# A change to a kernel

A Trainium2 kernel in Tile. Each change is traced through the code before it is run; then its result is given, and at the end why.

## The inputs

From the reference program:

~~~python
D_MODEL = 1024
BATCH = 1
SEQ = 512
DEPTH = 1
CHUNK = 64
Q_BLOCK = 128
TOKEN_BLOCK = 128
EPS = 1e-6
SB_HEADS = 8
SB_HEAD_DIM = 64
SB_WIDTH = SB_HEADS * SB_HEAD_DIM
MLA_HEADS = 8
MLA_NOPE_DIM = 64
MLA_ROPE_DIM = 32
MLA_QK_DIM = MLA_NOPE_DIM + MLA_ROPE_DIM
MLA_V_DIM = 64
MLA_Q_RANK = 384
MLA_KV_RANK = 256
MLA_WIDTH = MLA_HEADS * MLA_V_DIM
ROPE_THETA = 10000.0
MIX_WIDTH = SB_WIDTH + MLA_WIDTH
IN_SPLITS = (SB_WIDTH, 2 * SB_WIDTH, 3 * SB_WIDTH,
             3 * SB_WIDTH + MLA_Q_RANK,
             3 * SB_WIDTH + MLA_Q_RANK + MLA_KV_RANK)
IN_PROJ_WIDTH = 3 * SB_WIDTH + MLA_Q_RANK + MLA_KV_RANK + MLA_ROPE_DIM
PEER_HEADS = 8
PEER_N_KEYS = 128
PEER_N_EXPERTS = PEER_N_KEYS * PEER_N_KEYS
PEER_KEY_DIM = 256
PEER_HALF_DIM = PEER_KEY_DIM // 2
PEER_TOPK = 16
kernel_name = "hybrid_stickbreak_mla_peer_block"
_drawn_inputs = setup_inputs
def setup_inputs(seed: int = 0) -> dict:
    key = jax.random.key(seed)
    ks = jax.random.split(key, 20)
    f32 = jnp.float32
    def w(k_, shape, fan_in):
        return jax.random.normal(k_, shape, f32) * (fan_in ** -0.5)
    def gain(k_, shape):
        return 1.0 + 0.02 * jax.random.normal(k_, shape, f32)
    x = jax.random.normal(ks[0], (BATCH, SEQ, D_MODEL), f32)
    offset = jax.random.randint(ks[1], (BATCH, 1), 0, 1024, dtype=jnp.int32)
    positions = (offset + jnp.arange(SEQ, dtype=jnp.int32)[None, :]).astype(jnp.int32)
    return {
        "x": x,
        "positions": positions,
        "attn_norm": gain(ks[2], (DEPTH, D_MODEL)),
        "w_in": w(ks[3], (DEPTH, D_MODEL, IN_PROJ_WIDTH), D_MODEL),
        "cq_norm": gain(ks[4], (DEPTH, MLA_Q_RANK)),
        "w_uq": w(ks[5], (DEPTH, MLA_Q_RANK, MLA_HEADS * MLA_QK_DIM), MLA_Q_RANK),
        "ckv_norm": gain(ks[6], (DEPTH, MLA_KV_RANK)),
        "w_ukv": w(ks[7], (DEPTH, MLA_KV_RANK, MLA_HEADS * (MLA_NOPE_DIM + MLA_V_DIM)), MLA_KV_RANK),
        "q_norm": gain(ks[8], (DEPTH, MLA_QK_DIM)),
        "k_norm": gain(ks[9], (DEPTH, MLA_QK_DIM)),
        "sb_out_norm": gain(ks[10], (DEPTH, SB_WIDTH)),
        "mla_out_norm": gain(ks[11], (DEPTH, MLA_WIDTH)),
        "w_o": w(ks[12], (DEPTH, MIX_WIDTH, D_MODEL), MIX_WIDTH),
        "ffn_norm": gain(ks[13], (DEPTH, D_MODEL)),
        "peer_w_q": w(ks[14], (DEPTH, D_MODEL, PEER_HEADS * PEER_KEY_DIM), D_MODEL),
        "peer_sub_keys": w(ks[15], (DEPTH, 2, PEER_HEADS, PEER_N_KEYS, PEER_HALF_DIM), PEER_HALF_DIM),
        "peer_u": w(ks[16], (DEPTH, PEER_N_EXPERTS, D_MODEL), D_MODEL),
        "peer_v": w(ks[17], (DEPTH, PEER_N_EXPERTS, D_MODEL), D_MODEL),
    }
def setup_inputs(seed=0):
    import zlib
    import numpy as np
    out = dict(_drawn_inputs(seed))
    spreads = {}
    factors = {'attn_norm': 2.757,
     'cq_norm': 5.894,
     'ckv_norm': 3.828,
     'q_norm': 5.18,
     'k_norm': 5.21,
     'sb_out_norm': 5.402,
     'mla_out_norm': 5.436,
     'ffn_norm': 8.0,
     'peer_w_q': 5.32,
     'peer_sub_keys': 5.305,
     'peer_u': 5.844,
     'peer_v': 5.285}
    for name, (base, spread) in spreads.items():
        noise = np.random.default_rng([zlib.crc32(name.encode()), seed]).standard_normal(out[name].shape)
        drawn = base * np.exp(spread * noise) if base else spread * noise
        out[name] = __import__('jax').numpy.asarray(drawn.astype(out[name].dtype))
    for name, factor in factors.items():
        out[name] = (out[name] * factor).astype(out[name].dtype)
    return out
~~~

## The kernel

This version passes the check below. Parts that the changes do not touch are left out, as marked.

~~~python
import math
from contextlib import ExitStack
import numpy as np
import concourse.bacc as _bacc
import concourse.bass as bass
import concourse.tile as tile
from concourse import mybir
from concourse._compat import with_exitstack
from concourse.bass_utils import run_bass_kernel_spmd
F32 = mybir.dt.float32
F32R = mybir.dt.float32r
BF16 = mybir.dt.bfloat16
F16 = mybir.dt.float16
I32 = mybir.dt.int32
U32 = mybir.dt.uint32
AF = mybir.ActivationFunctionType
OP = mybir.AluOpType
AX = mybir.AxisListType
PS = bass.MemoryType.PSUM
P = 128
S = 512
D = 1024
KD = D // P
H = 8
NB = S // P
EPS = 1e-6
BIG = 1.0e30
NEG = -3.0e38
NKEY = 128
TOPK = 16
SLOTS = H * TOPK
TD = 384
GB = TD // P
GRP = 4
NG = NKEY // GRP
TB = 32
NTB = TD // TB
EQ = 8
LOC = {0: (0, 0), 1: (1, 0), 3: (1, 384), 2: (2, 0)}
BANKS = {"po": "o", "pl": "o", "pt": "t", "pm": "t", "y0": "x", "y1": "x", "y2": "x", "x0": "x", "x1": "x", "x2": "x"}
NBUF = {"o": 1, "t": 2, "x": 2}
CHUNKS = ((0, 512, (0,)), (1, 512, (1, 3)), (2, 256, (2,)))
LAG = 3
AHEAD = 100
GAHEAD = 300
MNB = 1
WB = 4
NW = 3
NR = 3
BEFORE = 76
STASH = 72
SCB = 4
EM0 = "ss0 lh0".split()
EM = "lm0 ss0 lh1 lo-1 sw0 lw0 so0".split()
ZB = 2
ORD0 = "x0 w0 x1 x2 w1 x3 x4 x5 x6 x7 t".split()
ORD1 = "g0 h0 l0 wh0 g1 h1 wl0 l1 s0 g2 s1 h2 g3 wh1 l2 h3 s2 g4 wl1 l3 h4 s3 g5 l4 h5 s4 g6 l5 h6 s5 g7 l6 h7 s6 l7 s7".split()
POOLQ = (1, 1)
POOLU = range(0, 32)
RATE = (0.5, 1.6, 1.1, 0.95, 0.5)
SEGS = ((0, 2, 16, 0), (2, 2, 8, 32), (4, 4, 4, 48), (8, 8, 2, 64))
NCAND = 80
GSCALE = 2.0 ** 15
QS = ((0, 5), (5, 8))
TWO_PI = 2.0 * math.pi
# ... lines 66 to 68 left out
MAGIC = 12582912.0
@with_exitstack
def hybrid_block(ctx: ExitStack, tc: tile.TileContext, A, out, out2, dbg=None, stop=None):
    nc = tc.nc
    dbg = dbg or {}
    def dump(name, ap):
        if name in dbg:
            nc.sync.dma_start(dbg[name], ap)
    def pool(stack, name, bufs=1, **kw):
        return stack.enter_context(tc.tile_pool(name=name, bufs=bufs, reuse_waits="tile", **kw))
    def copy_act(o, i, scale=1.0):
        return nc.scalar.activation(o, i, AF.Copy, scale=scale)
    keep = tc.keep_in_program_order
    def split(hi, lo, src, eng=None, fixed=False):
        a = copy_act(hi, src)
        if eng is nc.gpsimd:
            n = src.shape[-1] // 2
            for k in (slice(0, n), slice(n, 2 * n)):
                eng.tensor_sub(lo[:, k], src[:, k], hi[:, k].bitcast(F32))
            return
        b = nc.vector.tensor_sub(lo, src, hi.bitcast(F32))
        if fixed:
            keep(a)
            keep(b)
    def mm3(ps, wh, wl, xh, xl, start, stop):
        nc.tensor.matmul(ps, wh, xh, start=start, stop=False)
        nc.tensor.matmul(ps, wh, xl, start=False, stop=False)
        nc.tensor.matmul(ps, wl, xh, start=False, stop=stop)
    def wloader(ws, cap, nw=2, nr=3):
        def raw_load(src, n, name):
            raw = ws.tile([P, cap], F32, name=f"{name}_r", tag="wr", bufs=nr)[:, 0:n]
            nc.sync.dma_start(raw, src)
            return raw
        def wload(src, n, m, name, eng=None, fixed=False):
            with tc.high_priority(offset=AHEAD):
                return wload_(src, n, m, name, eng, fixed)
        def wload_(src, n, m, name, eng, fixed):
            return wsplit(raw_load(src, n * m, name), n, m, name, eng, fixed)
        def wparts(n, m, name):
            return [ws.tile([P, cap], F32R, name=f"{name}_{t}", tag=f"w{t}", bufs=nw)[:, 0:n * m] for t in "hl"]
        def wsplit(raw, n, m, name, eng=None, fixed=False):
            hi, lo = wparts(n, m, name)
            split(hi, lo, raw, eng, fixed)
            return wm3d((hi, lo), m)
        def wm3d(w, m):
            return [t.rearrange("p (n m) -> p n m", m=m) for t in w]
        return wload, raw_load, wparts, wm3d
    def ssum(acc, x, k):
        if k == 0:
            nc.gpsimd.tensor_copy(acc, x)
        else:
            nc.gpsimd.tensor_add(acc, acc, x)
    def rsqrt(pl, ps, n, tag, shape, into=None, fixed=False):
        v = pl.tile(shape, F32, name=f"rv_{tag}", tag=f"rv{shape[-1]}", bufs=1)
        nc.vector.tensor_scalar(v, ps, 1.0 / n, EPS, op0=OP.mult, op1=OP.add)
        r = (into or pl).tile(shape, F32, name=f"rr_{tag}", tag=f"rr_{tag}", bufs=1)
        a = nc.scalar.activation(r, v, AF.Ln)
        if fixed:
            keep(a)
        nc.scalar.activation(r, r, AF.Exp, scale=-0.5)
        nc.vector.scalar_tensor_tensor(v, v, -0.5, r, op0=OP.mult, op1=OP.mult)
        nc.vector.tensor_mul(v, v, r)
        nc.vector.scalar_tensor_tensor(r, v, 1.5, r, op0=OP.add, op1=OP.mult)
        return r
    cp = pool(ctx, "const")
    at = ctx.enter_context(ExitStack())
    ac = pool(at, "attc")
    def const(shape, dt, name, pl=ac):
        return pl.tile(shape, dt, name=name)
    gains = const([P, 31], F32, "gains", cp)
    g_attn, g_ffn = gains[:, 0:8], gains[:, 8:16]
    g_cq, g_ckv = gains[:, 16:19], gains[:, 19:21]
    g_sb, g_mla = gains[:, 21:25], gains[:, 25:29]
    g_q, g_k = gains[0:96, 29:30], gains[0:96, 30:31]
    ident = const([P, P], F32, "ident", cp)
    identb = const([P, P], BF16, "identb")
    ones = const([P, P], F32, "ones", cp)
    ntri = const([P, P], F32R, "ntri")
    causal = const([P, P], BF16, "causal")
    nones = const([P, P], F32R, "nones")
    nc.vector.memset(ones, 1.0)
    nc.gpsimd.affine_select(ident, ones, pattern=[[-1, P]], compare_op=OP.is_equal, fill=0.0,
                            base=0, channel_multiplier=1)
    def tables(tp, rows, posi):
        posf = tp.tile([P, NB], F32, name="posf")
        keep(nc.vector.tensor_copy(posf, posi))
        ang = tp.tile([P, NB, 16], F32, name="ang")
        rk = tp.tile([P, NB, 16], F32, name="rk")
        keep(nc.vector.tensor_mul(ang, posf[:, :, None].to_broadcast([P, NB, 16]),
                                  rows[:, None, 0:16].to_broadcast([P, NB, 16])))
        keep(nc.vector.tensor_scalar(rk, ang, 1.0 / TWO_PI, MAGIC, op0=OP.mult, op1=OP.add))
        keep(nc.vector.tensor_scalar(rk, rk, -MAGIC, None, op0=OP.add))
        for c in (C1, C2, C3):
            keep(nc.vector.scalar_tensor_tensor(ang, rk, -c, ang, op0=OP.mult, op1=OP.add))
        keep(nc.vector.tensor_scalar(ang, ang, math.pi, -math.pi, op0=OP.min, op1=OP.max))
        sin = tp.tile([P, NB, 16], F32, name="sin")
        cos = tp.tile([P, NB, 16], F32, name="cos")
        nsin = tp.tile([P, NB, 16], F32, name="nsin")
        hpi = tp.tile([P, 1], F32, name="hpi")
        nc.vector.memset(hpi, math.pi / 2)
        keep(nc.vector.scalar_tensor_tensor(cos, ang, -1.0, ang, op0=OP.mult, op1=OP.max))
        keep(nc.scalar.activation(sin, ang, AF.Sin))
        keep(nc.scalar.activation(cos, cos, AF.Sin, scale=-1.0, bias=hpi))
        def finish():
            keep(nc.scalar.preload_act_table_set("natural_log_exp_and_others"))
            products(tp, rows, sin, cos, nsin)
        return finish
    def products(tp, rows, sin, cos, nsin):
        nc.vector.tensor_scalar(nsin, sin, -1.0, None, op0=OP.mult)
        for tab, o in ((tabq, 16), (tabk, 48)):
            for half in range(2):
                hs = slice(16 * half, 16 * half + 16)
                g1 = rows[:, None, o + 16 * half:o + 16 * half + 16].to_broadcast([P, NB, 16])
                g2 = rows[:, None, o + 16 - 16 * half:o + 32 - 16 * half].to_broadcast([P, NB, 16])
                nc.vector.tensor_mul(tab[:, 0, :, hs], cos, g1)
                nc.vector.tensor_mul(tab[:, 1, :, hs], nsin if half == 0 else sin, g2)
        tri = tp.tile([P, P], F32, name="tri")
        nc.gpsimd.affine_select(tri, ones, pattern=[[-1, P]], compare_op=OP.is_ge, fill=0.0,
                                base=0, channel_multiplier=1)
        nc.vector.tensor_copy(identb, ident)
        nc.vector.tensor_scalar(ntri, tri, -1.0, None, op0=OP.mult)
        nc.vector.tensor_scalar(causal, tri, -BIG, None, op0=OP.mult)
        nc.vector.tensor_scalar(nones, ones, -1.0, None, op0=OP.mult)
    ap_ = pool(at, "stick")
    sbv = ap_.tile([P, NB, S], F32, name="sbv")
    sbq_h = ap_.tile([P, 4, S], F32R, name="sbq_h")
    sbq_l = ap_.tile([P, 4, S], F32R, name="sbq_l")
    sbk_h = ap_.tile([P, 4, S], F32R, name="sbk_h")
    sbk_l = ap_.tile([P, 4, S], F32R, name="sbk_l")
    def halves(h):
        par = h % 2
        return slice(64 * par, 64 * par + 64), slice(64 - 64 * par, 128 - 64 * par)
    la = at.enter_context(ExitStack())
    lp = pool(la, "latent")
    tabq = lp.tile([P, 2, NB, 32], F32, name="tabq")
    tabk = lp.tile([P, 2, NB, 32], F32, name="tabk")
    kp = lp.tile([P, NB, 32], F32, name="kp")
    kr = lp.tile([P, NB, 32], F32, name="kr")
    skp = lp.tile([P, NB], F32, name="skp")
    pz = pool(at, "pz", bufs=1, space=PS)
    pj = at.enter_context(ExitStack())
    pm = pool(pj, "pmm", bufs=5, space=PS)
    with ExitStack() as pr:
        pp = pool(pr, "proj", side="right")
        ws = pool(pr, "wstream", side="right")
        wload, raw_load, wparts, wm3d = wloader(ws, KD * P)
        hh = pp.tile([P, KD, S], F32R, name="hh")
        hl = pp.tile([P, KD, S], F32R, name="hl")
        xs = [lp.tile([P, 4, S], F32, name=f"xs{j}", tag=f"xs{j}") for j in range(2)]
        xs = [xs[kk // 4][:, kk % 4] for kk in range(KD)]
        rows = pp.tile([P, 80], F32, name="rows")
        posi = pp.tile([P, NB], I32, name="posi")
        raws = {}
        with tc.high_priority(offset=5 * AHEAD):
            nc.sync.dma_start(gains, A["gains"])
            for step in ORD0:
                if step == "t":
                    nc.sync.dma_start(posi, A["pos"])
                    nc.sync.dma_start(rows, A["rows"].to_broadcast([P, 80]))
                elif step[0] == "w":
                    raws[int(step[1])] = raw_load(A["wm"][int(step[1])], KD * P, f"wm{step[1]}")
                else:
                    nc.sync.dma_start(xs[int(step[1])], A["xT"][:, int(step[1])])
        psq = pz.tile([P, S], F32, name="psq", tag="z0")
        sqs = pp.tile([P, S], F32, name="sqs", tag="sqs", bufs=1)
        wm, xg = {}, {}
        for step in ORD1:
            what, k = step[:-1], int(step[-1])
            if what == "g":
                xg[k] = pp.tile([P, S], F32, name="xg", tag="xg", bufs=2)
                keep(nc.vector.tensor_scalar(xg[k], xs[k], g_attn[:, k:k + 1], None, op0=OP.mult))
            elif what == "h":
                keep(copy_act(hh[:, k], xg[k]))
            elif what == "l":
                keep(nc.vector.tensor_sub(hl[:, k], xg[k], hh[:, k].bitcast(F32)))
            elif what == "s":
                sq = pp.tile([P, S], F32, name="sq", tag="sq", bufs=2)
                keep(nc.scalar.activation(sq, xs[k], AF.Square))
                ssum(sqs, sq, k)
            elif what == "wh":
                wm[k] = wparts(KD, P, f"wm{k}")
                keep(copy_act(wm[k][0], raws[k]))
            else:
                keep(nc.vector.tensor_sub(wm[k][1], raws[k], wm[k][0].bitcast(F32)))
        wm = {k: wm3d(w, P) for k, w in wm.items()}
        tables(pp, rows, posi)()
        nc.tensor.matmul(psq, ones, sqs, start=True, stop=True)
        rs = rsqrt(pp, psq, D, "x", [P, S])
        ptr = pz.tile([P, S], F32, name="ptr", tag="z1")
        for b in range(NB):
            nc.tensor.transpose(ptr[:, b * P:(b + 1) * P], rs[:, b * P:(b + 1) * P], ident)
        rcol = pp.tile([P, NB], F32, name="rcol")
        nc.vector.tensor_copy(rcol, ptr[:, ::P])
        def project(w, name):
            ps = pm.tile([P, S], F32, name=f"ps_{name}", tag="mm")
            for kk in range(KD):
                mm3(ps, w[0][:, kk], w[1][:, kk], hh[:, kk], hl[:, kk], kk == 0, kk == KD - 1)
            return ps
        def lowrank(first, n, width, gain, name):
            raw = pp.tile([P, n, S], F32, name=f"{name}_raw", tag="lr_raw", bufs=1)
            pv = pz.tile([P, S], F32, name=f"{name}_v", tag="z2")
            sqs = pp.tile([P, S], F32, name="sqs", tag="sqs", bufs=1)
            for m in range(n):
                w = wm[first + m] if first + m in wm else wload(A["wm"][first + m], KD, P, f"wm{first + m}")
                ps = project(w, f"{name}{m}")
                nc.vector.tensor_mul(raw[:, m], ps, rs)
                sq = pp.tile([P, S], F32, name="sq", tag="sq", bufs=2)
                nc.scalar.activation(sq, raw[:, m], AF.Square)
                if m < n - 1:
                    ssum(sqs, sq, m)
            nc.tensor.matmul(pv, ones, sqs, start=True, stop=False)
            nc.tensor.matmul(pv, ones, sq, start=False, stop=True)
            r = rsqrt(pp, pv, width, name, [P, S])
            hi = lp.tile([P, n, S], F32R, name=f"{name}_h")
            lo = lp.tile([P, n, S], F32R, name=f"{name}_l")
            for m in range(n):
                nc.vector.scalar_tensor_tensor(raw[:, m], raw[:, m], gain[:, m:m + 1], r, op0=OP.mult, op1=OP.mult)
                split(hi[:, m], lo[:, m], raw[:, m])
            return hi, lo
        cq = lowrank(0, 3, 384, g_cq, "cq")
        ckv = lowrank(3, 2, 256, g_ckv, "ckv")
        with ExitStack() as wv_:
            vp = pool(wv_, "wv", bufs=4)
            for j in range(2):
                js = slice(272 * j, 272 * j + 272)
                pv = [pm.tile([P, 272], F32, name=f"pv{b}{j}", tag="mm") for b in range(NB)]
                for kk in range(KD):
                    wvh = vp.tile([P, 272], F32R, name=f"wvh{j}{kk}", tag="wvh")
                    wvl = vp.tile([P, 272], F32R, name=f"wvl{j}{kk}", tag="wvl")
                    split(wvh, wvl, raw_load(A["wv"][:, kk, js], 272, f"wv{j}{kk}"))
                    st, sp = kk == 0, kk == KD - 1
                    for b in range(NB):
                        bs = slice(b * P, (b + 1) * P)
                        nc.tensor.matmul(pv[b], hh[:, kk, bs], wvh, start=st, stop=False)
                        nc.tensor.matmul(pv[b], hl[:, kk, bs], wvh, start=False, stop=False)
                        nc.tensor.matmul(pv[b], hh[:, kk, bs], wvl, start=False, stop=sp)
                for b in range(NB):
                    if j == 0:
                        copy_act(sbv[:, b, 0:272], pv[b], scale=rcol[:, b:b + 1])
                    else:
                        copy_act(sbv[:, b, 272:512], pv[b][:, 0:240], scale=rcol[:, b:b + 1])
                        copy_act(kp[:, b], pv[b][:, 240:272], scale=rcol[:, b:b + 1])
        dump("sbv", sbv)
        w2 = la.enter_context(ExitStack())
        w2p = pool(w2, "w2")
        wqh = w2p.tile([P, 3, 768], F32R, name="wqh")
        wql = w2p.tile([P, 3, 768], F32R, name="wql")
        wkh = lp.tile([P, 2, 1024], F32R, name="wkh", tag="xs0")
        wkl = lp.tile([P, 2, 1024], F32R, name="wkl", tag="xs1")
        for m in range(8):
            ps = project(wload(A["wqk"][m], KD, P, f"wqk{m}"), f"qk{m}")
            t = pp.tile([P, S], F32, name="qkt", tag="qkt", bufs=2)
            if m % 2 == 0:
                nc.vector.scalar_tensor_tensor(t, ps, 0.125, rs, op0=OP.mult, op1=OP.mult)
                split(sbq_h[:, m // 2], sbq_l[:, m // 2], t)
            else:
                nc.vector.tensor_mul(t, ps, rs)
                split(sbk_h[:, m // 2], sbk_l[:, m // 2], t)
            if m < 3:
                split(wqh[:, m], wql[:, m], raw_load(A["wuq"][:, m], 768, f"wuq{m}"))
            elif m < 5:
                split(wkh[:, m - 3], wkl[:, m - 3], raw_load(A["wukv"][:, m - 3], 1024, f"wukv{m}"))
    om = ctx.enter_context(ExitStack())
    op_ = pool(om, "mixed", side="right")
    mixh = [op_.tile([P, 4, S], F32R, name=f"mixh{j}") for j in range(2)]
    mixl = [op_.tile([P, 4, S], F32R, name=f"mixl{j}") for j in range(2)]
    osq = [op_.tile([P, S], F32, name=f"osq{j}") for j in range(2)]
    rs_ = [None, None]
    wo, pairs = {}, {}
    def mixed(j, m, fixed=False):
        pt = pairs[j]
        hi, lo, gm = mixh[j][:, m], mixl[j][:, m], (g_sb, g_mla)[j][:, m:m + 1]
        a = copy_act(hi, pt, scale=gm)
        b = nc.vector.scalar_tensor_tensor(lo, pt, gm, hi.bitcast(F32), op0=OP.mult, op1=OP.subtract)
        if fixed:
            keep(a)
            keep(b)
    ml = at.enter_context(ExitStack())
    mp = pool(ml, "heads", side="right")
    qn = mp.tile([P, NB, H, 96], F32, name="qn")
    kn = mp.tile([P, NB, H, 96], F32, name="kn")
    vm = mp.tile([P, NB, H, 64], F32, name="vm")
    def rotate(pl, dst, src, tab, shape, nm, eng=nc.vector):
        u = pl.tile(shape, F32, name=f"ru{nm}", tag=f"ru{len(shape)}", bufs=2)
        w = pl.tile(shape, F32, name=f"rw{nm}", tag=f"rw{len(shape)}", bufs=2)
        half = shape[:-1] + [16]
        eng.tensor_mul(w[..., 0:16], src[..., 16:32], tab[1][..., 0:16].to_broadcast(half))
        eng.tensor_mul(w[..., 16:32], src[..., 0:16], tab[1][..., 16:32].to_broadcast(half))
        eng.tensor_mul(u, src, tab[0].to_broadcast(shape))
        eng.tensor_add(dst, u, w)
    def mmz(z, o, lhsT, rhs, start=False):
        nc.tensor.matmul(z[:, o:o + rhs.shape[-1]], lhsT, rhs, start=start, stop=False, skip_group_check=True)
    st_, stacks = {}, {}
    def stack_tiles(pl, k):
        t = [pl.tile([P, S], F32R, name=f"{nm}{k}") for nm in ("k2", "q2", "q0")]
        nc.gpsimd.memset(t[2][halves(k + 1)[0]].bitcast(F32), 0.0)
        return t
    def stack(h, t):
        own, other = halves(h)
        m = h // 2
        nc.vector.tensor_copy(t[0][other], sbk_l[own, m])
        nc.vector.tensor_copy(t[1][other], sbq_h[own, m])
        nc.gpsimd.tensor_copy(t[0][own], sbk_h[own, m])
        nc.gpsimd.tensor_copy(t[1][own], sbq_h[own, m])
        nc.gpsimd.tensor_copy(t[2][own], sbq_l[own, m])
        stacks[h] = t
    def stick_scores(h, pl, tp):
        k2, q2, q0 = stacks.pop(h)
        z = [pz.tile([P, S], F32, name=f"z{h}{c}", tag=f"z{c}") for c in range(3)]
        sh, sl = {}, {}
        for c, cn, sbs in CHUNKS:
            for sb in sbs:
                o, t0 = LOC[sb][1], sb * P
                ks = slice(t0, t0 + P)
                mmz(z[c], o, k2[:, ks], q2[:, t0:], start=(sb != 3))
                mmz(z[c], o, k2[:, ks], q0[:, t0:])
                mmz(z[c], o, identb, causal)
            w = tp.tile([P, S], F32, name=f"w{h}{c}", tag="w", bufs=WB if h else 1)[:, 0:cn]
            sh[c] = pl.tile([P, cn], F32R, name=f"sh{h}{c}", tag=f"sh{c}", bufs=1)
            sl[c] = pl.tile([P, cn], F32R, name=f"sl{h}{c}", tag=f"sl{c}", bufs=1)
            nc.scalar.activation(w, z[c][:, 0:cn], AF.Abs)
            nc.scalar.activation(w, w, AF.Exp, scale=-1.0)
            nc.scalar.activation(w, w, AF.Ln, bias=1.0)
            nc.vector.scalar_tensor_tensor(w, z[c][:, 0:cn], 0.0, w, op0=OP.max, op1=OP.add)
            split(sh[c], sl[c], w)
        st_[h] = (z, sh, sl)
    early = pool(ml, "early", side="right")
    stk = [stack_tiles(early, 0)]
    stack(0, stk[0])
    with ExitStack() as pr:
        pp = pool(pr, "headt", side="right")
        sq = pp.tile([P, NB, 32], F32, name="sqp")
        nc.scalar.activation(sq, kp, AF.Square)
        nc.vector.reduce_sum(skp, sq, axis=AX.X)
        rotate(pp, kr, kp, (tabk[:, 0], tabk[:, 1]), [P, NB, 32], "k")
        for b in range(NB):
            if b == ZB and "ss0" in EM0:
                stick_scores(0, early, early)
            bs = slice(b * P, (b + 1) * P)
            pq = [pm.tile([P, 96 * (h1 - h0)], F32, name=f"pq{b}{h0}", tag="mm") for h0, h1 in QS]
            for m in range(3):
                for j, (h0, h1) in enumerate(QS):
                    js = slice(96 * h0, 96 * h1)
                    nc.tensor.matmul(pq[j], cq[0][:, m, bs], wqh[:, m, js], start=(m == 0), stop=False)
                    nc.tensor.matmul(pq[j], cq[1][:, m, bs], wqh[:, m, js], start=False, stop=False)
                    nc.tensor.matmul(pq[j], cq[0][:, m, bs], wql[:, m, js], start=False, stop=(m == 2))
            pk = [pm.tile([P, S], F32, name=f"pk{b}{j}", tag="mm") for j in range(2)]
            for m in range(2):
                for j in range(2):
                    js = slice(S * j, S * j + S)
                    nc.tensor.matmul(pk[j], ckv[0][:, m, bs], wkh[:, m, js], start=(m == 0), stop=False)
                    nc.tensor.matmul(pk[j], ckv[1][:, m, bs], wkh[:, m, js], start=False, stop=False)
                    nc.tensor.matmul(pk[j], ckv[0][:, m, bs], wkl[:, m, js], start=False, stop=(m == 1))
            sq = pp.tile([P, H, 96], F32, name="sqq", tag="sqq", bufs=2)
            for j, (h0, h1) in enumerate(QS):
                nc.scalar.activation(sq[:, h0:h1], pq[j].rearrange("p (h d) -> p h d", d=96), AF.Square)
            sk = pp.tile([P, H, 64], F32, name="sqk", tag="sqk", bufs=2)
            pkk = pk[0].rearrange("p (h d) -> p h d", d=64)
            nc.scalar.activation(sk, pkk, AF.Square)
            ss = pp.tile([P, 2 * H], F32, name="ss", tag="ss", bufs=2)
            nc.vector.reduce_sum(ss[:, 0:H], sq, axis=AX.X)
            nc.vector.reduce_sum(ss[:, H:], sk, axis=AX.X)
            nc.vector.tensor_scalar(ss[:, H:], ss[:, H:], skp[:, b:b + 1], None, op0=OP.add)
            r = rsqrt(pp, ss, 96, f"qk{b}", [P, 2 * H])
            last = b == NB - 1
            eng = nc.vector if last else nc.gpsimd
            for j, (h0, h1) in enumerate(QS):
                nc.vector.tensor_mul(qn[:, b, h0:h1], pq[j].rearrange("p (h d) -> p h d", d=96),
                                     r[:, h0:h1, None].to_broadcast([P, h1 - h0, 96]))
            rotate(pp, qn[:, b, :, 64:96], qn[:, b, :, 64:96], (tabq[:, 0, b, None], tabq[:, 1, b, None]),
                   [P, H, 32], f"q{b}", eng)
            nc.vector.tensor_mul(kn[:, b, :, 0:64], pkk, r[:, H:, None].to_broadcast([P, H, 64]))
            eng.tensor_mul(kn[:, b, :, 64:96], kr[:, b, None, :].to_broadcast([P, H, 32]),
                           r[:, H:, None].to_broadcast([P, H, 32]))
            copy_act(vm[:, b], pk[1].rearrange("p (h d) -> p h d", d=64))
    la.close()
    pj.close()
    with ExitStack() as aa:
# ... lines 447 to 449 left out
        aug = ax.tile([104, S], F32, name="aug")
        augk = tp.tile([P, S], F32, name="augk", tag="w", bufs=WB)
        nc.sync.dma_start(aug[96:104], A["aug"][:, 0])
        nc.sync.dma_start(augk[96:104], A["aug"][:, 1])
        qa = [ax.tile([104, S], F32R, name=f"qa{k}") for k in range(2)]
        ka = [ax.tile([104, S], F32R, name=f"ka{k}") for k in range(2)]
        mxp = [ax.tile([P, 104], F32, name=f"mxp{k}") for k in range(2)]
        for k in range(2):
            nc.gpsimd.memset(mxp[k][:, 0:96], 0.0)
            nc.gpsimd.memset(mxp[k][:, 96:100], 1.0)
            nc.vector.tensor_copy(qa[k][96:104], aug[96:104])
            nc.vector.tensor_copy(ka[k][96:104], augk[96:104])
        stk.append(stack_tiles(ax, 1))
        stack(1, stk[1])
        def bank(nm, shape=None):
            tag = BANKS[nm[:2]]
            return pa.tile(shape or [P, S], F32, name=nm, tag=tag, bufs=NBUF[tag])
        def stick_weights(h):
            z, sh, sl = st_[h]
            a = {}
            for c, cn, sbs in CHUNKS:
# ... lines 471 to 477 left out
                a[c] = tp.tile([P, cn], F32, name=f"a{h}{c}", tag=f"a{c}")
                nc.scalar.activation(a[c], z[c][:, 0:cn], AF.Exp)
            st_[h] = a
        def stick_out(h):
            hs, a = slice(h * 64, (h + 1) * 64), st_.pop(h)
            own, other = halves(h)
            if h % 2 == 0:
                pl = op_ if h == H - 2 else tp
                pairs[0] = pl.tile([P, S], F32, name=f"pair0{h}", tag="pair0", bufs=1)
            o = pairs[0][own]
            po = bank(f"po{h}")
            for sb, rows in ((0, other), (1, own), (2, own), (3, other)):
                c, k = LOC[sb]
                nc.tensor.matmul(po[rows, sb * P:], sbv[:, sb, hs], a[c][:, k:k + (NB - sb) * P],
                                 start=(sb < 2), stop=(sb >= 2), skip_group_check=True)
            copy_act(o, po[other])
            nc.vector.tensor_add(o[:, P:], o[:, P:], po[own, P:])
            pair_done(0, h)
        def pair_done(j, h):
            if h % 2 == 0:
                return
            if h < H - 1:
                mixed(j, h // 2)
            if h == 1:
                nc.gpsimd.tensor_mul(osq[j], pairs[j], pairs[j])
            else:
                sq = tp.tile([P, S], F32, name=f"sq{j}{h}", tag=f"sq{j}", bufs=1)
                nc.gpsimd.tensor_mul(sq, pairs[j], pairs[j])
                nc.gpsimd.tensor_add(osq[j], osq[j], sq)
        lt = {}
        def latent_heads(h):
            parts = []
            for nm, src, g, hi in (("q", qn, g_q, qa[h % 2]), ("k", kn, g_k, ka[h % 2])):
                pt = bank(f"pt{nm}{h}")
                for b in range(NB):
                    nc.tensor.transpose(pt[0:96, b * P:(b + 1) * P], src[:, b, h, :], ident)
                lo = tp.tile([96, S], F32R, name=f"{nm}l{h}", tag=f"{nm}l")
                copy_act(hi[0:96], pt[0:96], scale=g)
                nc.vector.scalar_tensor_tensor(lo, pt[0:96], g, hi[0:96].bitcast(F32), op0=OP.mult, op1=OP.subtract)
                parts += [hi, lo]
            lt[h] = parts
# ... lines 519 to 534 left out
        def latent_weights(h):
            qh, ql, kh, kl = lt[h]
            p = {}
            for c, cn, sbs in CHUNKS:
# ... lines 539 to 545 left out
                p[c] = tp.tile([P, cn], F32, name=f"p{h}{c}", tag=f"p{c}")
                nc.scalar.activation(p[c], x[:, 0:cn], AF.Exp, scale=96 ** -0.5)
            lt[h] = p
        def latent_out(h):
            p = lt.pop(h)
            own, other = halves(h)
            if h % 2 == 0:
                pl = op_ if h == H - 2 else tp
                pairs[1] = pl.tile([P, S], F32, name=f"pair1{h}", tag="pair1", bufs=1)
# ... lines 555 to 560 left out
            r = tp.tile([P, S], F32, name=f"r{h}", tag="r", bufs=1)
# ... lines 562 to 564 left out
        def scores_and_next(h):
            stick_scores(h, tp if h % 2 else early, tp)
            if h + 1 < H:
                stack(h + 1, stk[(h + 1) % 2])
        STEPS = {"lh": latent_heads, "lm": latent_max, "lw": latent_weights, "lo": latent_out,
# ... lines 570 to 584 left out
    dp = ctx.enter_context(tc.tile_pool(name="scratch", bufs=1, space=bass.MemoryType.DRAM))
    gd = dp.tile([NG, P, NTB, GRP, TB], F32, name="gd")
    pd = dp.tile([NG, P, GRP, TD], F32, name="pd")
    rp = pool(ctx, "resid")
    x2 = rp.tile([P, KD, S], F32, name="x2")
    acc = rp.tile([P, D], F32, name="acc")
    ws = pool(ctx, "stream")
    wload, raw_load, _, _ = wloader(ws, KD * P, NW, NR)
    hn_ = ctx.enter_context(ExitStack())
    np_ = pool(hn_, "natural")
    h2n = np_.tile([P, D], F32, name="h2n")
    pe_ = ctx.enter_context(ExitStack())
    hp = pool(pe_, "hid")
    h2h = hp.tile([P, KD, S], F32R, name="h2h")
    h2l = hp.tile([P, KD, S], F32R, name="h2l")
# ... lines 600 to 602 left out
    eh = ep.tile([P, KD, S], F32R, name="eh")
    el = ep.tile([P, KD, S], F32R, name="el")
    def scales():
        for j in range(2):
            ps = pm.tile([P, S], F32, name=f"ptr{j}", tag="sc")
            nc.tensor.matmul(ps, ones, osq[j], start=True, stop=True)
            rs_[j] = rsqrt(xp, ps, 512, f"mix{j}", [P, S], fixed=True)
    pv = pm.tile([P, S], F32, name="pv2", tag="sc")
    sqs = xp.tile([P, S], F32, name="sqs2", tag="sqs", bufs=1)
    pso = {}
    def project(dc, j):
        if j == 0:
            if dc not in wo:
                wo[dc] = wload(A["wo"][dc], KD, P, f"wo{dc}")
        ps = pso[dc, j] = pm.tile([P, S], F32, name=f"pso{dc}{j}", tag="mm", bufs=4)
        for kk in range(4):
            mm3(ps, wo[dc][0][:, 4 * j + kk], wo[dc][1][:, 4 * j + kk], mixh[j][:, kk], mixl[j][:, kk],
                kk == 0, kk == 3)
# ... lines 621 to 627 left out
    for dc in range(KD):
# ... lines 629 to 631 left out
        x = xp.tile([P, S], F32, name="xr", tag="xr", bufs=2)
        nc.sync.dma_start(x, A["xT"][:, dc])
        t = [xp.tile([P, S], F32, name=f"pn{j}", tag=f"pn{j}", bufs=2) for j in range(2)]
# ... lines 635 to 638 left out
        xg = xp.tile([P, S], F32, name="xg2", tag="xg", bufs=2)
        nc.vector.tensor_scalar(xg, x2[:, dc], g_ffn[:, dc:dc + 1], None, op0=OP.mult)
        split(eh[:, dc], el[:, dc], xg)
        sq = xp.tile([P, S], F32, name="sq2", tag="sq", bufs=2)
# ... lines 643 to 645 left out
    nc.tensor.matmul(pv, ones, sqs, start=True, stop=False)
    nc.tensor.matmul(pv, ones, sq, start=False, stop=True)
    r2 = rsqrt(xp, pv, D, "h2", [P, S], hp)
    def query(h, c, hi, lo):
        w = wload(A["wq"][2 * h + c], KD, P, f"wq{h}{c}", nc.gpsimd if POOLQ[c] and h else None)
        ps = pm.tile([P, S], F32, name=f"psx{h}{c}", tag="mm", bufs=4)
        for kk in range(KD):
            mm3(ps, w[0][:, kk], w[1][:, kk], hi[:, kk], lo[:, kk], kk == 0, kk == KD - 1)
        return ps
    early_q = [query(0, c, eh, el) for c in range(2)]
    for half in range(2):
        pt = [pm.tile([P, 4, P], F32, name=f"ptn{half}{j}", tag="g") for j in range(2)]
        for q in range(4):
            dc = 4 * half + q
            t = xp.tile([P, S], F32, name="h2r", tag="h2r", bufs=5)
# ... lines 661 to 673 left out
    eidx = gp.tile([P, SLOTS], I32, name="eidx")
    coef = gp.tile([P, SLOTS], F32, name="coef")
    pre = gp.tile([P, SLOTS], F32, name="pre")
    gate = gp.tile([P, SLOTS], F32, name="gate")
    ready = [0]
    def gathers():
        rows = []
        def fetch(table, s, use):
            row = gp.tile([P, D], F32, name=f"row_{s}", tag="row", bufs=LAG + 2)
            tc.keep_in_program_order(nc.gpsimd.indirect_dma_start(
                out=row, out_offset=None, in_=table,
                in_offset=bass.IndirectOffsetOnAxis(ap=eidx[:, s:s + 1], axis=0)))
            rows.append((use, row, s))
        def use_u(row, s):
            tc.keep_in_program_order(nc.vector.tensor_tensor_reduce(row, row, h2n, 1.0, 0.0, OP.mult, OP.add,
                                                                    pre[:, s:s + 1]))
            if s % TOPK == TOPK - 1:
                hs = slice(s - TOPK + 1, s + 1)
                nc.scalar.activation(coef[:, hs], pre[:, hs], AF.Gelu)
                nc.vector.tensor_mul(coef[:, hs], coef[:, hs], gate[:, hs])
        def use_v(row, s):
            tc.keep_in_program_order(nc.vector.scalar_tensor_tensor(acc, row, coef[:, s:s + 1], acc,
                                                                    op0=OP.mult, op1=OP.add))
# ... lines 697 to 710 left out
    def gath(n, after=None):
        owed[0] += n
        if owed[0] < 1.0:
            return
        if after is not None:
            tok = gp.tile([1, 1], F32, name="tok", tag="tok", bufs=4)
            tc.keep_in_program_order(nc.gpsimd.tensor_copy(tok, after[0:1, 0:1].bitcast(F32)))
        while owed[0] >= 1.0:
            owed[0] -= 1.0
            if not next(gen, False):
                return
    kept = {}
    def keep_group(pl, g, **kw):
        t = pl.tile([P, GRP, TD], F32, name=f"kept{g}", **kw)
        kept.update({g * GRP + m: t[:, m] for m in range(GRP)})
# ... lines 726 to 731 left out
    ioti = sp_.tile([P, P], I32, name="ioti")
    nc.gpsimd.iota(ioti, pattern=[[1, P]], base=0, channel_multiplier=0)
    iota = sp_.tile([P, 64, 2], F16, name="iota")
    nc.vector.tensor_copy(iota, ioti.rearrange("p (a b) -> p a b", b=2))
    iom = sp_.tile([P, TOPK, TOPK], BF16, name="iom")
    nc.vector.tensor_copy(iom, ioti[:, 0:TOPK, None].to_broadcast([P, TOPK, TOPK]))
    bi = sp_.tile([P, NB, H, TOPK], F32, name="bi")
    bj = sp_.tile([P, NB, H, TOPK], F32, name="bj")
    bg = sp_.tile([P, NB, H, TOPK], F32, name="bg")
    def first(i):
        g, m = i // GRP, i % GRP
        w = wload(A["ut"][i], KD, P, f"u{i}", nc.gpsimd if i in POOLU else None)
        ps = pm.tile([P, TD], F32, name=f"psu{i}", tag="mm", bufs=4)
        for kk in range(KD):
# ... lines 746 to 750 left out
        else:
            if m == 0:
                first.buf = pp_.tile([P, GRP, TD], F32, name=f"p{i}", tag="p", bufs=2)
# ... lines 754 to 761 left out
    def more(n, k=0):
        first.rate = k
        for _ in range(round(2 * n)):
            next(steps, None)
    def top16(v, ix, s, width, nm):
        s2 = sp_.tile([P, width], F32, name=f"s2{nm}", tag=f"s2{width}", bufs=2)
        nc.vector.max(v[:, 0:8], s)
        nc.vector.max_index(ix[:, 0:8], v[:, 0:8], s)
        nc.vector.match_replace(s2, v[:, 0:8], s, NEG)
        nc.vector.max(v[:, 8:16], s2)
        nc.vector.max_index(ix[:, 8:16], v[:, 8:16], s2)
    rt_ = sel_.enter_context(ExitStack())
    sp_ = pool(rt_, "route", side="right")
    def queries(h):
        skr = sp_.tile([P, 2 * P], F32, name=f"skr{h}", tag="skr", bufs=2)
        nc.sync.dma_start(skr, A["sk"][:, 2 * h:2 * h + 2, :])
        skh = sp_.tile([P, 2, P], F32R, name=f"skh{h}", tag="skh", bufs=2)
        skl = sp_.tile([P, 2, P], F32R, name=f"skl{h}", tag="skl", bufs=2)
        split(skh, skl, skr.rearrange("p (c n) -> p c n", c=2))
        both = []
        for c in range(2):
            if h:
                q = query(h, c, h2h, h2l)
            else:
                q = sp_.tile([P, S], F32, name=f"tq{c}", tag="tq", bufs=1)
                nc.vector.tensor_mul(q, early_q[c], r2)
            qh = sp_.tile([P, S], F32R, name=f"qh{h}{c}", tag="qh", bufs=2)
            ql = sp_.tile([P, S], F32R, name=f"ql{h}{c}", tag="ql", bufs=2)
# ... lines 790 to 792 left out
    def scores(h, parts):
        both = []
        for c, (qh, ql, kh, kl) in enumerate(parts):
            pc = pm.tile([P, NB, P], F32, name=f"pc{h}{c}", tag="sc")
# ... lines 797 to 801 left out
            sc = sp_.tile([P, NB, P], F32, name=f"sc{h}{c}", tag="sc", bufs=SCB)
# ... lines 803 to 806 left out
    for h in range(H):
# ... lines 808 to 812 left out
        tv = sp_.tile([P, 2, NB, TOPK], F32, name=f"tv{h}", tag="tv", bufs=2)
        ti = sp_.tile([P, 2, NB, TOPK], U32, name=f"ti{h}", tag="ti", bufs=2)
# ... lines 815 to 817 left out
        ca = sp_.tile([P, NB, NCAND], F32, name=f"ca{h}", tag="ca", bufs=2)
# ... lines 819 to 823 left out
        bv = sp_.tile([P, NB, TOPK], F32, name=f"bv{h}", tag="bv", bufs=2)
        bp = sp_.tile([P, NB, TOPK], I32, name=f"bp{h}", tag="bp", bufs=2)
        for b in range(NB):
            top16(bv[:, b], bp[:, b].bitcast(U32), ca[:, b], NCAND, f"{h}{b}")
        w_, u_, a_, t_ = [sp_.tile([P, NB, TOPK], I32, name=f"dec{k}{h}", tag=f"dec{k}", bufs=1) for k in range(4)]
# ... lines 829 to 835 left out
        ab = sp_.tile([P, 2, NB, TOPK], BF16, name=f"ab{h}", tag="ab", bufs=2)
        copy_act(ab[:, 0], a_)
        copy_act(ab[:, 1], t_)
        ti2 = sp_.tile([P, 2, NB * TOPK, 2], BF16, name=f"ti2{h}", tag="ti2", bufs=2)
        copy_act(ti2, ti.rearrange("p c t k -> p c (t k)")[:, :, :, None].to_broadcast([P, 2, NB * TOPK, 2]))
        for c, dst in ((0, bi), (1, bj)):
            full = [P, NB, TOPK, TOPK]
            eq = sp_.tile(full, BF16, name=f"eq{h}{c}", tag="eq", bufs=2)
# ... lines 844 to 848 left out
        d = sp_.tile([P, NB, TOPK], F32, name=f"d{h}", tag="dd", bufs=2)
        nc.vector.tensor_sub(d, bv, bv[:, :, 0:1].to_broadcast([P, NB, TOPK]))
        nc.scalar.activation(d, d, AF.Exp)
        sm = sp_.tile([P, NB], F32, name=f"sm{h}", tag="sm", bufs=2)
# ... lines 853 to 865 left out
    for b in range(GB):
        pt = pm.tile([P, 4, P], F32, name=f"pt{b}", tag="sc")
# ... lines 868 to 870 left out
        iT = sp_.tile(two, F16, name=f"iT{b}", tag="iT", bufs=2)
        jT = sp_.tile(two, F16, name=f"jT{b}", tag="jT", bufs=2)
        nc.vector.tensor_copy(iT, pt[:, 0, :, None].to_broadcast(two))
        nc.vector.tensor_copy(jT, pt[:, 1, :, None].to_broadcast(two))
        gT = [sp_.tile(two, F16, name=f"gT{b}{k}", tag=f"gT{k}", bufs=2) for k in range(2)]
        res = sp_.tile([P, P], F32, name=f"res{b}", tag="res", bufs=2)
# ... lines 877 to 879 left out
        for q in range(P // TB):
            gbuf = sp_.tile([P, NKEY, TB], F32, name=f"gbuf{b}{q}", tag="gbuf", bufs=2)
            for e in range(TB // EQ):
                t0 = q * TB + e * EQ
                full = [P, EQ, 64, 2]
                def per_token(a):
                    return a[:, t0:t0 + EQ, None, :].to_broadcast(full)
                def tokens(nm):
                    return sp_.tile(full, F16, name=f"{nm}{b}{t0}", tag=nm, bufs=2)
# ... lines 889 to 897 left out
                for t4 in range(EQ // 4):
                    pg = pm.tile([P, 4, P], F32, name=f"pg{b}{t0}{t4}", tag="g")
# ... lines 900 to 916 left out
    gr0 = kp_.tile([P, NTB, GRP, TB], F32, name="gr0")
# ... lines 918 to 923 left out
    pacc = [pm.tile([P, TD], F32, name=f"pacc{dc}") for dc in range(KD)]
    order = [*range(stash, NKEY), *range(stash)]
    for n, i in enumerate(order):
        g, m = i // GRP, i % GRP
        if m == 0:
            if i < stash:
                pr = kp_.tile([P, GRP, TD], F32, name=f"pr{g}", **ring)
# ... lines 931 to 933 left out
            if n:
                gr = cp_.tile([P, NTB, GRP, TB], F32, name=f"gr{g}", tag="gr", bufs=3)
# ... lines 936 to 942 left out
        ch = cp_.tile([P, TD], F32R, name=f"ch{i}", tag="ch", bufs=3)
        cl = cp_.tile([P, TD], F32R, name=f"cl{i}", tag="cl", bufs=3)
# ... lines 945 to 954 left out
def lay(i):
    f = np.float32
    def c(a):
        return np.ascontiguousarray(a)
    def col(g):
        return g.reshape(-1, P).T
    def tiles(m):
        K, N = m.shape
        return c(m.reshape(K // P, P, N // P, P).transpose(2, 1, 0, 3))
    def kmajor(m):
        return c(m.reshape(-1, P, m.shape[1]).transpose(1, 0, 2))
    R = {}
    R["xT"] = c(i["x"][0].T.reshape(KD, P, S).transpose(1, 0, 2))
    R["pos"] = c(i["positions"].reshape(NB, P).T)
    half, own = (np.arange(S) % P < 64), np.arange(S) // P == np.arange(NB)[:, None]
# ... lines 970 to 984 left out
    R["wm"] = tiles(w[:, 1536:2176])
# ... lines 986 to 998 left out
def kernel(**inputs):
    arrays = lay({k: np.asarray(v) for k, v in inputs.items()})
    nc = _bacc.Bacc("TRN2", target_bir_lowering=False, num_devices=1)
    A = {n: nc.dram_tensor(n, a.shape, mybir.dt.from_np(a.dtype), kind="ExternalInput").ap() for n, a in arrays.items()}
    out = nc.dram_tensor("out_0_dram", (KD, P, TD), F32, kind="ExternalOutput").ap()
    out2 = nc.dram_tensor("out_1_dram", (S - TD, D), F32, kind="ExternalOutput").ap()
# ... lines 1005 to 1012 left out
~~~

## The check

Each version is built for the chip and then run in the instruction-level simulator with its race detector on. The run must end, and the outputs must be finite and agree with the reference within bounds. A version can fail by a data race, a semaphore race, a deadlock, NaN or inf, wrong values, a read of memory that it has not written, or a refusal by the build. The simulator fills memory that was never written with NaN and refuses most reads of bytes that still belong to an earlier tile. Tile gives a tile its slot at its first write; tiles of one tag take their slots in the order in which the code first writes them, while other ready work may be reordered; a deadlock over slots is found when the kernel is built. The race detector takes semaphore waits and drains, with what follows from them, as order. Queue order serves between TensorE's matmuls and transposes, except in the row-tile case below; on another engine it does not order a compute instruction's write after an earlier compute instruction's read, whatever the distance. It also counts as data races, when nothing orders them, two engines on one PSUM bank and 32-partition quadrant, reads included; two matmuls from different row tiles of one tiling mode into one bank and quadrant; and two Pool instructions in which different Q7 cores both read or both write the same 16 partitions, the cores being counted from each operand's start partition. A wait on an engine's compute instruction covers its earlier compute instructions. Most reads of SBUF or PSUM bytes last written under another tensor's name are refused, padding included.

## Change 1, to the kernel above

~~~diff
--- before.py
+++ after.py
@@ -53,8 +53,9 @@
 EM0 = "ss0 lh0".split()
 EM = "lm0 ss0 lh1 lo-1 sw0 lw0 so0".split()
 ZB = 2
-ORD0 = "x0 w0 x1 x2 w1 x3 x4 x5 x6 x7 t".split()
-ORD1 = "g0 h0 l0 wh0 g1 h1 wl0 l1 s0 g2 s1 h2 g3 wh1 l2 h3 s2 g4 wl1 l3 h4 s3 g5 l4 h5 s4 g6 l5 h6 s5 g7 l6 h7 s6 l7 s7".split()
+ORD0 = "x0 x1 x2 w1 x3 x4 x5 x6 x7 w2 t".split()
+ORD1 = "h0 wg0 l0 wg1 h1 wm0 l1 h2 wm1 l2 h3 l3 wh1 h4 wl1 l4 s0 h5 l5 s1 h6 l6 wh2 s2 h7 l7 wl2 s3 s4 s5 s6 s7".split()
+WARM = 13
 POOLQ = (1, 1)
 POOLU = range(0, 32)
 RATE = (0.5, 1.6, 1.1, 0.95, 0.5)
@@ -220,7 +221,10 @@
         posi = pp.tile([P, NB], I32, name="posi")
         raws = {}
         with tc.high_priority(offset=5 * AHEAD):
-            nc.sync.dma_start(gains, A["gains"])
+            raws[0] = ws.tile([P, KD * P], F32, name="wm0_r", tag="wr", bufs=3)
+            nc.scalar.dma_start(gains, A["gains"])
+            for half in range(2):
+                nc.scalar.dma_start(raws[0][:, 512 * half:512 * half + 512], A["wm"][0][:, 4 * half:4 * half + 4])
             for step in ORD0:
                 if step == "t":
                     nc.sync.dma_start(posi, A["pos"])
@@ -231,16 +235,24 @@
                     nc.sync.dma_start(xs[int(step[1])], A["xT"][:, int(step[1])])
         psq = pz.tile([P, S], F32, name="psq", tag="z0")
         sqs = pp.tile([P, S], F32, name="sqs", tag="sqs", bufs=1)
-        wm, xg = {}, {}
+        idle = pp.tile([P, S], BF16, name="idle")
+        nc.gpsimd.memset(idle, 0.0)
+        warm = pz.tile([P, S], F32, name="warm", tag="z2")
+        for k in range(WARM):
+            nc.tensor.matmul(warm, idle[:, 0:P], idle, start=True, stop=True)
+        wm = {0: wparts(KD, P, "wm0")}
         for step in ORD1:
             what, k = step[:-1], int(step[-1])
-            if what == "g":
-                xg[k] = pp.tile([P, S], F32, name="xg", tag="xg", bufs=2)
-                keep(nc.vector.tensor_scalar(xg[k], xs[k], g_attn[:, k:k + 1], None, op0=OP.mult))
-            elif what == "h":
-                keep(copy_act(hh[:, k], xg[k]))
+            half = slice(512 * k, 512 * k + 512)
+            if what == "h":
+                keep(copy_act(hh[:, k], xs[k], scale=g_attn[:, k:k + 1]))
             elif what == "l":
-                keep(nc.vector.tensor_sub(hl[:, k], xg[k], hh[:, k].bitcast(F32)))
+                keep(nc.vector.scalar_tensor_tensor(hl[:, k], xs[k], g_attn[:, k:k + 1], hh[:, k].bitcast(F32),
+                                                    op0=OP.mult, op1=OP.subtract))
+            elif what == "wg":
+                keep(copy_act(wm[0][0][:, half], raws[0][:, half]))
+            elif what == "wm":
+                keep(nc.vector.tensor_sub(wm[0][1][:, half], raws[0][:, half], wm[0][0][:, half].bitcast(F32)))
             elif what == "s":
                 sq = pp.tile([P, S], F32, name="sq", tag="sq", bufs=2)
                 keep(nc.scalar.activation(sq, xs[k], AF.Square))
@@ -251,33 +263,24 @@
             else:
                 keep(nc.vector.tensor_sub(wm[k][1], raws[k], wm[k][0].bitcast(F32)))
         wm = {k: wm3d(w, P) for k, w in wm.items()}
-        tables(pp, rows, posi)()
-        nc.tensor.matmul(psq, ones, sqs, start=True, stop=True)
-        rs = rsqrt(pp, psq, D, "x", [P, S])
-        ptr = pz.tile([P, S], F32, name="ptr", tag="z1")
-        for b in range(NB):
-            nc.tensor.transpose(ptr[:, b * P:(b + 1) * P], rs[:, b * P:(b + 1) * P], ident)
-        rcol = pp.tile([P, NB], F32, name="rcol")
-        nc.vector.tensor_copy(rcol, ptr[:, ::P])
         def project(w, name):
             ps = pm.tile([P, S], F32, name=f"ps_{name}", tag="mm")
             for kk in range(KD):
                 mm3(ps, w[0][:, kk], w[1][:, kk], hh[:, kk], hl[:, kk], kk == 0, kk == KD - 1)
             return ps
-        def lowrank(first, n, width, gain, name):
-            raw = pp.tile([P, n, S], F32, name=f"{name}_raw", tag="lr_raw", bufs=1)
-            pv = pz.tile([P, S], F32, name=f"{name}_v", tag="z2")
-            sqs = pp.tile([P, S], F32, name="sqs", tag="sqs", bufs=1)
+        def lowrank_raw(pss, name):
+            n = len(pss)
+            raw = pp.tile([P, n, S], F32, name=f"{name}_raw")
+            sqs = pp.tile([P, S], F32, name=f"sqs{name}")
             for m in range(n):
-                w = wm[first + m] if first + m in wm else wload(A["wm"][first + m], KD, P, f"wm{first + m}")
-                ps = project(w, f"{name}{m}")
-                nc.vector.tensor_mul(raw[:, m], ps, rs)
+                nc.vector.tensor_mul(raw[:, m], pss[m], rs)
                 sq = pp.tile([P, S], F32, name="sq", tag="sq", bufs=2)
                 nc.scalar.activation(sq, raw[:, m], AF.Square)
-                if m < n - 1:
-                    ssum(sqs, sq, m)
-            nc.tensor.matmul(pv, ones, sqs, start=True, stop=False)
-            nc.tensor.matmul(pv, ones, sq, start=False, stop=True)
+                ssum(sqs, sq, m)
+            return raw, sqs
+        def lowrank(raw, sqs, n, width, gain, name):
+            pv = pz.tile([P, S], F32, name=f"{name}_v", tag="z2")
+            nc.tensor.matmul(pv, ones, sqs, start=True, stop=True)
             r = rsqrt(pp, pv, width, name, [P, S])
             hi = lp.tile([P, n, S], F32R, name=f"{name}_h")
             lo = lp.tile([P, n, S], F32R, name=f"{name}_l")
@@ -285,8 +288,18 @@
                 nc.vector.scalar_tensor_tensor(raw[:, m], raw[:, m], gain[:, m:m + 1], r, op0=OP.mult, op1=OP.mult)
                 split(hi[:, m], lo[:, m], raw[:, m])
             return hi, lo
-        cq = lowrank(0, 3, 384, g_cq, "cq")
-        ckv = lowrank(3, 2, 256, g_ckv, "ckv")
+        pss = [project(wm[m], f"c{m}") for m in range(3)]
+        tables(pp, rows, posi)()
+        nc.tensor.matmul(psq, ones, sqs, start=True, stop=True)
+        rs = rsqrt(pp, psq, D, "x", [P, S])
+        cq = lowrank_raw(pss, "cq")
+        pss = [project(wload(A["wm"][m], KD, P, f"wm{m}"), f"c{m}") for m in (3, 4)]
+        ptr = pz.tile([P, S], F32, name="ptr", tag="z1")
+        for b in range(NB):
+            nc.tensor.transpose(ptr[:, b * P:(b + 1) * P], rs[:, b * P:(b + 1) * P], ident)
+        rcol = pp.tile([P, NB], F32, name="rcol")
+        nc.vector.tensor_copy(rcol, ptr[:, ::P])
+        ckv = lowrank_raw(pss, "ckv")
         with ExitStack() as wv_:
             vp = pool(wv_, "wv", bufs=4)
             for j in range(2):
@@ -297,6 +310,10 @@
                     wvl = vp.tile([P, 272], F32R, name=f"wvl{j}{kk}", tag="wvl")
                     split(wvh, wvl, raw_load(A["wv"][:, kk, js], 272, f"wv{j}{kk}"))
                     st, sp = kk == 0, kk == KD - 1
+                    if (j, kk) == (0, 1):
+                        cq = lowrank(*cq, 3, 384, g_cq, "cq")
+                    if (j, kk) == (0, 6):
+                        ckv = lowrank(*ckv, 2, 256, g_ckv, "ckv")
                     for b in range(NB):
                         bs = slice(b * P, (b + 1) * P)
                         nc.tensor.matmul(pv[b], hh[:, kk, bs], wvh, start=st, stop=False)
~~~

### Trace

**1. The hunks.**
- Constants: `ORD0` loses `w0` and gains `w2`. `ORD1` drops `g`, adds `wg`, `wm` and `wh2`/`wl2`. `WARM = 13`.
- - Loads: `raws[0]` (tag `wr`) comes in two halves on the ScalarE queue, and `gains` comes on the ScalarE queue too.
- New `idle` (BF16, `pp`) and `warm` (PSUM, `pz`, tag `z2`). `xg` is removed; `h` and `l` apply the gain directly. `wm[0]` is split by halves.
- `lowrank` splits into `lowrank_raw` and `lowrank`. `raw` and `sqs` lose their shared tags.
- New order: three `project`, `tables`, `psq`, `rs`, `cq` raw, two `project`, `ptr`, `ckv` raw.
- The `lowrank` calls move into the `wv` loop at (0,1) and (0,6).

**2. Do the ring sizes fit?** The call is `wloader(ws, KD * P)`, so the defaults `nw=2, nr=3` hold. `NW` and `NR` go only to the later `wloader(ws, KD * P, NW, NR)`. Tag `wr` has 3 slots, and `wm0_r`, `wm1_r`, `wm2_r` take exactly three, so these loads wait for no slot. Tags `wh` and `wl` have 2 slots each, from `bufs=nw` in `wparts`.

**3. Slots of `wh` and `wl` through `ORD1`.**
- `wg0` first writes `wm0_h`: `wh` slot 1 of 2. `wm0` first writes `wm0_l`: `wl` slot 1 of 2.
- `wh1` and `wl1` take the second slots.
- - `wh2` is a third tile of tag `wh` and needs `wm0_h` or `wm1_h` released. Before the change, `ORD1` held only `wh0` and `wh1`, so this wait is new inside `ORD1`.
- - The release follows every accessor of `wm0_h`: `wg0` and `wg1` on ScalarE, `wm0` and `wm1` on VectorE, and the matmuls of `project(wm[0], "c0")` that read it, `kk` = 0..7.
- At `kk = 7`, `mm3(ps, w[0][:, kk], w[1][:, kk], hh[:, kk], hl[:, kk], ...)` issues `matmul(ps, wh, xh)` with `wh = wm0_h[:, 7]` and `xh = hh[:, 7]`, then `matmul(ps, wh, xl)` with `hl[:, 7]`.
- So the slot for `wm2_h` is free only after `h7` and `l7` have run.

**4. Where is `h7` relative to `wh2`?** The tail of `ORD1` is `h6 l6 wh2 s2 h7 l7 wl2 s3`.
- `wh2` is `keep(copy_act(wm[k][0], raws[k]))`, on ScalarE.
- `h7` is `keep(copy_act(hh[:, k], xs[k], scale=...))`, also on ScalarE, and written after `wh2`.
- `keep = tc.keep_in_program_order`. The kept ScalarE sequence is h0, wg0, wg1, h1, h2, h3, wh1, h4, s0, h5, s1, h6, wh2, s2, h7, s3 and onward.
- Tile may reorder free work, which would let `h7` pass a stalled `wh2`, but both are kept. The Trainium skill, in "PSUM — Partial Sum Buffer", states that the ScalarE queue is strict FIFO, so the hardware does not overtake either.

**5. The cycle.**
- `wh2` waits for a `wh` slot, held by `wm0_h` and `wm1_h`.
- `wm0_h` is released after the `kk = 7` matmuls of `c0`. `wm1_h` is released after the `kk = 7` matmuls of `c1`, so the other slot has the same dependence.
- Those matmuls read `hh[:, 7]`, written by `h7`.
- `h7` is kept behind `wh2`.

The loop closes on either slot and involves no timing. On VectorE `wl2` comes after `l7`, which is the safe side: `wm0_l` needs only `hh[:, 0..7]` and the earlier matmuls. The misplaced step is `wh2` alone. The Trainium skill does not say how `keep_in_program_order` is defined. The reading rests on its name and on its use here to pin the interleaving that `ORD1` spells out.

**6. Does an earlier refusal come first? Space.** Each `[P, S]` F32 tile is 2048 B per partition.
- Removed from `pp`: `xg`, 2 × 2048 = 4096 B.
- Added: `ckv_raw` as its own tile, 4096 B (`cq_raw` 6144 B replaces `lr_raw` 6144 B). If the named tiles get separate tags, `sqscq` and `sqsckv` add 4096 B, and `idle` adds 1024 B. The net growth is at most 5120 B.
- Live during the projection, in KiB: `ap_` 8 + 32 = 40; `lp` with `xs` 16, `cq` 12, `ckv` 8, tables about 3, total 39; `hh` and `hl` 32; `ws` 7 × 4 = 28; other `pp` tiles about 35; `w2p` 18; `vp` 8.5; constants about 2.5.
- The sum is near 203 KiB against about 208 usable if everything is counted at once. However, `vp` closes before `w2p` opens, which leaves roughly 194. That is more than 5 KiB under the limit.
- PSUM keeps `z0`, `z1`, `z2` and five `mm` banks, 8 in all; `warm` reuses `z2`.

**7. Operands.**
- `raws[0][:, 0:512]` takes `A["wm"][0][:, 0:4]`, which is 4 × 128 = 512 elements per partition, F32 to F32 with no cast, so the ScalarE queue can issue it. The second half covers 512:1024.
- `half` is used only by `wg` and `wm`, with k = 0 or 1, so it stays inside 1024.
- The warm matmul has stationary `idle[:, 0:P]`, moving `idle` of 512 columns and F32 output of one bank. `nc.gpsimd.memset(idle, 0.0)` writes all of `idle` first, in SBUF.
- `l` reads `xs[k]` and `hh[:, k]`, both SBUF from partition 0, with the `gains` pointer also at partition 0. It gives x·g − hi, the same value as before.

**8. `z2`.** The order is `warm`, `cq_v`, `ckv_v`, then the stick scores. `warm` has 13 writers and no reader, so its release follows the last matmul. Each later tile opens with `start=True` over the full bank, so the zeros are overwritten.

**9. `mm` slots.** c0, c1 and c2 take three slots, c3 and c4 the other two. `tensor_mul(raw[:, m], pss[m], rs)` frees them, and `rs` depends on `psq`, which depends only on `sqs` from s0..s7. The four `pv` tiles get slots as those multiplies finish. `lowrank` uses `z2`, not `mm`, so it does not wait on the open `pv` groups and cannot clear their bits. No second cycle arises here.

**10. Sums and names.** `ssum(sqs, sq, m)` now runs for every `m`: a copy at 0, then adds, so a single `ones` matmul gives the full sum. The new `sqs` tiles carry no `tag="sqs"`, so they do not compete with the x sum. `rs` is bound before `lowrank_raw` is called. `rr_x` has its own tag, and the shared `rv512` slot is used in the order x, cq, ckv. `cq` and `ckv` are rebound to (hi, lo) before the head loop reads them.

**11. Weighing.** Values, operands, PSUM and space all check out. The one fault is the slot cycle of step 5: a third `wh` tile is written by a kept ScalarE instruction ahead of `h7`, while both slots wait on matmuls that need `h7`. It holds on every schedule, and a deadlock over slots shows when the kernel is built. The remaining doubt is whether `keep` binds `wh2` and `h7` as strictly as read. The forecast is a deadlock.

Verdict before the run: it deadlocks (chance of passing: 8 in 100).

### Result

The version deadlocked.

~~~text
DeadlockException: Deadlock detected!
Tile wm2_h_170 (needed by I-172, InstActivation from kernel.py::81) is waiting for a slot of tag 'wh' of pool 'wstream' (bufs=2); all of that tag's slots are held by wm0_h_140, wm1_h_154.
Tile wv00_r_415 (needed by I-416, InstDMACopy from kernel.py::101) is waiting for a slot of tag 'wr' of pool 'wstream' (bufs=3); all of that tag's slots are held by wm2_r_118, wm3_r_327, wm4_r_358.
If the tiles on a line above must be live at the same time, raise bufs= for their tag or give some of them another tag.
  line 1022, in kernel: with tile.TileContext(nc) as tc:
~~~

## Trying a fix

Step 5 found this fault. wm2_h_170 is the tile `wh2` writes; wm0_h_140 and wm1_h_154 fill the two `wh` slots. wv00_r_415 is the consequence: wm2_r_118 cannot be released before `wh2` and `wl2`. Moving `wh2` behind `h7` and `l7` suffices, without a third slot.

~~~diff
--- before.py
+++ after.py
@@ -55,5 +55,5 @@
 ZB = 2
 ORD0 = "x0 x1 x2 w1 x3 x4 x5 x6 x7 w2 t".split()
-ORD1 = "h0 wg0 l0 wg1 h1 wm0 l1 h2 wm1 l2 h3 l3 wh1 h4 wl1 l4 s0 h5 l5 s1 h6 l6 wh2 s2 h7 l7 wl2 s3 s4 s5 s6 s7".split()
+ORD1 = "h0 wg0 l0 wg1 h1 wm0 l1 h2 wm1 l2 h3 l3 wh1 h4 wl1 l4 s0 h5 l5 s1 h6 l6 s2 h7 l7 wh2 wl2 s3 s4 s5 s6 s7".split()
 WARM = 13
 POOLQ = (1, 1)
~~~

With `h7` and `l7` ahead of `wh2`, the `c0` matmuls can finish and release wm0_h and wm0_l, so `wh2`, `wl2` and the later raw loads can proceed. The order change adds no tile or bytes. What remains is a fault the deadlock hid: the `lowrank` calls now stand between the opened `pv` groups. They show no cycle in the printed code. Chance of passing: 85 in 100.

The patched version passed the check.

The run confirms that two `wh` slots suffice once `wh2` stands behind `h7` and `l7`; the patched version was not run on a chip. The patch cures the fault and keeps the rest of the change. It takes no workable order away: with two slots `wh2` could never run before `h7`, since the `c0` matmuls need `h7`. `s3` to `s7` still stand behind `wh2` and its wait for the `c0` matmuls.

## Why change 1 failed

In an unbroken kept sequence such as `ORD1`'s, a kept step that first writes into a reused slot must stand behind every kept step of its own engine that the slot's release needs. The rule comes from `bufs=nw` and `keep` in the code. Before the change, `ORD1` split only two weights, `wh0` and `wh1`, for two slots. The third came through `wload` in `lowrank`, after the loop and not kept, so its wait held no kept step back.

On a chip. The build stops while the instructions are being ordered, so no program exists and nothing reaches a chip.

The trace in hindsight. Steps 3 to 5 decided it. The pass after moving one step bears out the reading of `keep` that steps 5 and 11 left in doubt.

The figures of step 6 hold on a recount. `sqs` 2, `sq` 4, `idle` 1, raws 6 + 4, `sqscq` and `sqsckv` 4, `rv512` 2, three `rr` tiles 6 and `qkt` 4 give 33 KiB, about 35 with the small tiles. `tabq` and `tabk` at 1 KiB each and `kp` and `kr` at 0.5 each give 3. The total was an estimate; the patched version keeps all those tiles and passes, and no second fault was hidden.

Step 8 is false in saying that each later `z2` tile is overwritten over the full bank. That is true of `cq_v` and `ckv_v`. The stick-score tile of chunk 2 is written through `q2[:, t0:]` with `t0 = 256`, which covers 256 columns. The printed lines read only those columns (`z[c][:, 0:cn]` with `cn = 256`), so the slip has no bearing on the result.

To carry over. When a hand-ordered, kept sequence gains another tile of a tag, count the tag's `bufs`; if the new tile needs a released slot, check that every kept step of that engine on which the slot's release depends, directly or through other engines, stands before it.
